# A change to a kernel

A Trainium2 kernel in Tile. Each change is traced through the code before it is run; then its result is given, and at the end why.

## The inputs

From the reference program:

~~~python
D_MODEL = 2048
BATCH = 1
SEQ = 256
DEPTH = 1
DEC_BATCH = 8
DEC_SEQ = 8
PAST_LEN = 1024
PAGE_SIZE = 128
D_CONV = D_MODEL // 2
CONV_WIDTH = 3
HEAD_DIM = 64
N_HEADS = (D_MODEL // 2) // HEAD_DIM
N_KV_HEADS = N_HEADS // 4
GROUP = N_HEADS // N_KV_HEADS
D_ATTN = N_HEADS * HEAD_DIM
D_KV = N_KV_HEADS * HEAD_DIM
WINDOW = 128
NUM_BUCKETS = 32
MAX_DISTANCE = 128
D_FF = -(-8 * D_MODEL // (3 * 256)) * 256
EPS = 1e-6
SPLIT_SIZES = (D_CONV, D_CONV, D_CONV, D_ATTN, D_KV, D_KV, D_MODEL, D_MODEL)
D_IN_PROJ = 3 * D_CONV + D_ATTN + 2 * D_KV + 2 * D_MODEL
kernel_name = 'hybrid_shortconv_swa_sink_decoder_step'
_drawn_inputs = setup_inputs
def setup_inputs(seed: int = 0) -> dict:
    key = jax.random.key(seed)
    ks = jax.random.split(key, 20)
    f32 = jnp.float32
    wc = min(WINDOW, PAST_LEN)
    def nrm(k, shape, scale):
        return jax.random.normal(k, shape, f32) * scale
    return {
        'x_prompt': nrm(ks[0], (BATCH, SEQ, D_MODEL), 1.0),
        'x_sample': nrm(ks[1], (DEC_BATCH, DEC_SEQ, D_MODEL), 1.0),
        'cache_k': nrm(ks[2], (DEPTH, DEC_BATCH, wc, N_KV_HEADS, HEAD_DIM), 1.0),
        'cache_v': nrm(ks[3], (DEPTH, DEC_BATCH, wc, N_KV_HEADS, HEAD_DIM), 1.0),
        'state_conv': nrm(ks[4], (DEPTH, DEC_BATCH, CONV_WIDTH - 1, D_CONV), 1.0),
        'rel_bias': nrm(ks[5], (NUM_BUCKETS, N_HEADS), 0.5),
        'w_in': nrm(ks[6], (DEPTH, D_MODEL, D_IN_PROJ), D_MODEL ** -0.5),
        'w_conv': nrm(ks[7], (DEPTH, CONV_WIDTH, D_CONV), CONV_WIDTH ** -0.5),
        'w_conv_out': nrm(ks[8], (DEPTH, D_CONV, D_MODEL), D_CONV ** -0.5),
        'sinks': nrm(ks[9], (DEPTH, N_HEADS), 0.5),
        'w_attn_out': nrm(ks[10], (DEPTH, D_ATTN, D_MODEL), D_ATTN ** -0.5),
        'w_o': nrm(ks[11], (DEPTH, D_MODEL, D_MODEL), D_MODEL ** -0.5),
        'g_mix': 1.0 + nrm(ks[12], (DEPTH, D_MODEL), 0.02),
        'g_ffn': 1.0 + nrm(ks[13], (DEPTH, D_MODEL), 0.02),
        'w_gate': nrm(ks[14], (DEPTH, D_MODEL, D_FF), D_MODEL ** -0.5),
        'w_up': nrm(ks[15], (DEPTH, D_MODEL, D_FF), D_MODEL ** -0.5),
        'w_down': nrm(ks[16], (DEPTH, D_FF, D_MODEL), D_FF ** -0.5),
        'g_final': 1.0 + nrm(ks[17], (D_MODEL,), 0.02),
    }
def setup_inputs(seed=0):
    import zlib
    import numpy as np
    out = dict(_drawn_inputs(seed))
    spreads = {}
    factors = {'sinks': 8.0, 'g_ffn': 4.149, 'g_final': 2.825}
    for name, (base, spread) in spreads.items():
        noise = np.random.default_rng([zlib.crc32(name.encode()), seed]).standard_normal(out[name].shape)
        drawn = base * np.exp(spread * noise) if base else spread * noise
        out[name] = __import__('jax').numpy.asarray(drawn.astype(out[name].dtype))
    for name, factor in factors.items():
        out[name] = (out[name] * factor).astype(out[name].dtype)
    return out
~~~

## The kernel

This version passes the check below.

~~~python
import math
from contextlib import ExitStack
import concourse.bass as bass
import concourse.tile as tile
from concourse import mybir
from concourse._compat import with_exitstack
F32 = mybir.dt.float32
F32R = mybir.dt.float32r
AF = mybir.ActivationFunctionType
ALU = mybir.AluOpType
AX = mybir.AxisListType
PSUM = bass.MemoryType.PSUM
D = 2048
TP, NB, TS = 256, 8, 8
T = TP + NB * TS
DC = 1024
NH, NKV, HD, GRP = 16, 4, 64, 4
DKV = NKV * HD
WIN = 128
NBK = 32
FF = 5632
EPS = 1e-6
NEG = -1.0e30
P = 128
KC = D // P
CW = 256
KT = 4
O_B, O_C, O_H, O_Q = 0, DC, 2 * DC, 3 * DC
O_K = O_Q + NH * HD
O_V = O_K + DKV
O_GC = O_V + DKV
O_GA = O_GC + D
EL = 384
TOK = [(0, 128), (128, 128), (256, 64)]
@with_exitstack
def hybrid_layer(ctx: ExitStack, tc: tile.TileContext, a: dict, o: list):
    nc = tc.nc
    y_p, y_s, nk_p, nv_p, ncv_p, nk_s, nv_s, ncv_s = o
    w_in = a["w_in"][0]
    w_co = a["w_conv_out"][0]
    w_ao = a["w_attn_out"][0]
    w_o = a["w_o"][0]
    w_g = a["w_gate"][0]
    w_u = a["w_up"][0]
    w_d = a["w_down"][0]
    cst = ctx.enter_context(tc.tile_pool(name="cst", bufs=1))
    wp = ctx.enter_context(tc.tile_pool(name="wp", bufs=3))
    wk = ctx.enter_context(tc.tile_pool(name="wk", bufs=2))
    acc = ctx.enter_context(tc.tile_pool(name="acc", bufs=4, space=PSUM))
    aux = ctx.enter_context(tc.tile_pool(name="aux", bufs=4, space=PSUM))
    dr = ctx.enter_context(tc.tile_pool(name="dr", bufs=1, space=bass.MemoryType.DRAM))
    def ps_acc(name):
        return acc.tile([P, 512], F32, tag="acc", name=name)
    def ps_aux(name):
        return aux.tile([P, 512], F32, tag="aux", name=name)
    uid = [0]
    def u(s):
        uid[0] += 1
        return f"{s}_{uid[0]}"
    def after(*marks):
        es = ExitStack()
        for m in marks:
            es.enter_context(tc.issue_after(m.ins))
        return es
    UL = TP + 2 + NB * (TS + 2)
    def tmp(tag, name):
        return wk.tile([P, UL], F32, tag=tag, name=u(name))
    def raw_tile():
        return wp.tile([P, KT, CW], F32, tag="wraw", name=u("wraw"), bufs=4)
    def part_tiles():
        hi = wp.tile([P, KT, CW], F32R, tag="whi", name=u("whi"), bufs=3)
        lo = wp.tile([P, KT, CW], F32R, tag="wlo", name=u("wlo"), bufs=3)
        return hi, lo
    def split_to(hi, lo, src):
        last["hi"] = nc.scalar.activation(hi, src, AF.Copy)
        last["lo"] = nc.vector.tensor_sub(lo, src, hi.bitcast(F32))
    def load_cols(w, k0, n, c0, behind=()):
        raw = raw_tile()
        nc.sync.dma_start(
            raw[:, :n, :],
            w[k0 * P:(k0 + n) * P, c0:c0 + CW].rearrange("(k p) n -> p k n", p=P),
        )
        hi, lo = part_tiles()
        with after(*behind):
            split_to(hi[:, :n, :], lo[:, :n, :], raw[:, :n, :])
        return hi, lo
    side_work = [None]
    pending = []
    last = {}
    def tick():
        if side_work[0] is not None:
            with after(*last.values()):
                next(side_work[0], None)
    def product(load, nk, xh, xl, name, tiles=None, loaded=None, before=None, late=None):
        ps = [ps_acc(u(name)) for _ in range(2)]
        k0 = 0
        for n in tiles or [min(KT, nk - k) for k in range(0, nk, KT)]:
            hi, lo = load(k0, n)
            if loaded:
                loaded()
            order = [(k, c) for k in range(n) for c in range(2)]
            if k0 + n == nk:
                order.sort(key=lambda kc: kc[1])
            for k, c in order:
                kc = k0 + k
                if before and c == 0:
                    before(kc)
                if late and k0 + n == nk and (k, c) == (2, 1):
                    late(ps)
                for i, (w, x) in enumerate(((hi, xh), (hi, xl), (lo, xh))):
                    last["mm"] = nc.tensor.matmul(
                        ps[c][:, :T], w[:, k, c * P:(c + 1) * P], x(kc),
                        start=(kc == 0 and i == 0), stop=(kc == nk - 1 and i == 2),
                    )
            k0 += n
            while pending:
                with after(last["lo"]):
                    pending.pop(0)()
            tick()
        return ps
    def flip(ap):
        *rest, (step, n) = ap.ap
        return bass.AP(ap.tensor, ap.offset + (n - 1) * step, [*rest, (-step, n)])
    ident = cst.tile([P, P], F32, name="ident")
    nc.gpsimd.memset(ident, 0.0)
    ident_in = nc.gpsimd.affine_select(
        out=ident, in_=ident, compare_op=ALU.not_equal, fill=1.0, base=0, pattern=[[-1, P]],
        channel_multiplier=1,
    )
    ones = cst.tile([P, P], F32, name="ones")
    nc.vector.memset(ones, 1.0)
    busy = cst.tile([P, 512], mybir.dt.bfloat16, name="busy")
    nc.vector.memset(busy, 1.0)
    vecs = cst.tile([P, 56], F32, name="vecs")
    g_mix = vecs[:, 0:16]
    g_ffn = vecs[:, 16:32]
    wcv = vecs[:, 32:56]
    st_sb = cst.tile([P, 8, 2 * NB], F32, name="st_sb")
    sink_bc = cst.tile([P, NH], F32, name="sink_bc")
    nsink = cst.tile([P, NH], F32, name="nsink")
    sink_s = cst.tile([P, 1], F32, name="sink_s")
    bias_s = cst.tile([P, WIN + TS], F32, name="bias_s")
    blk = cst.tile([64, NB], F32, name="blk")
    rb = cst.tile([P, T], F32, name="rb")
    rbsq = cst.tile([P, T], F32, name="rbsq")
    rbq = cst.tile([P, T], F32, name="rbq")
    def rstd_of(ss, shape, name, pool, out=None):
        v = pool.tile(shape, F32, tag=f"rs_v{shape[1]}", name=u(name))
        nc.vector.tensor_scalar(v, ss, 1.0 / D, EPS, op0=ALU.mult, op1=ALU.add)
        return inv_root(v, shape, name, pool, out)
    def inv_root(v, shape, name, pool, out=None):
        s = pool.tile(shape, F32, tag=f"rs_s{shape[1]}", name=u(name))
        r = pool.tile(shape, F32, tag=f"rs_r{shape[1]}", name=u(name))
        last["root"] = nc.scalar.activation(s, v, AF.Sqrt)
        nc.vector.reciprocal(r, s)
        nc.vector.scalar_tensor_tensor(s, r, -0.5, r, op0=ALU.mult, op1=ALU.mult)
        nc.vector.tensor_mul(s, s, v)
        out = r if out is None else out
        last["inv"] = nc.vector.scalar_tensor_tensor(out, s, 1.5, r, op0=ALU.add, op1=ALU.mult)
        return out
    xp = ctx.enter_context(tc.tile_pool(name="xp", bufs=1))
    xh_t = xp.tile([P, KC, T], F32R, tag="xh", name="xh_t")
    xl_t = xp.tile([P, KC, T], F32R, tag="xl", name="xl_t")
    hT = xp.tile([P, KC, T], F32, name="hT")
    e_scr = dr.tile([NH, EL], F32, name="e_scr")
    def xh(kc):
        return xh_t[:, kc, :]
    def xl(kc):
        return xl_t[:, kc, :]
    def in_pair(c0, name, **kw):
        return product(lambda k0, n: load_cols(w_in, k0, n, c0), KC, xh, xl, name, **kw)
    zp = ExitStack()
    zz = zp.enter_context(tc.tile_pool(name="zz", bufs=1, side="right"))
    qs = zz.tile([P, 2, NB, GRP * TS], F32, name="qs")
    kT = zz.tile([P, 2, T], F32, name="kT")
    vT = zz.tile([P, 2, T], F32, name="vT")
    vn = [zz.tile([P, DKV], F32, name=f"vn{t}") for t in range(3)]
    sp = ExitStack()
    st = sp.enter_context(tc.tile_pool(name="st", bufs=1))
    vrow = st.tile([56, P], F32, name="vrow")
    xs = [st.tile([P, D], F32, name=f"x{t}") for t in range(3)]
    nc.vector.memset(xs[2][64:, :], 0.0)
    XB = [2, 2, 4, 4, 4]
    def x_load(i):
        cs = slice(sum(XB[:i]) * P, sum(XB[:i + 1]) * P)
        for t, (t0, tn) in enumerate(TOK):
            src = a["x_prompt"][0, t0:t0 + tn, :] if t < 2 else a["x_sample"].flatten_outer_dims()
            eng = nc.scalar if (i, t) in ((0, 1), (0, 2), (1, 2)) else nc.sync
            eng.dma_start(xs[t][:tn, cs], src[:, cs])
    nc.scalar.dma_start(vrow[0:16, :], a["g_mix"][0].rearrange("(k p) -> k p", p=P))
    x_load(0)
    wm = ps_aux("wm")
    for _ in range(9):
        nc.tensor.matmul(wm, busy[:, :P], busy, start=True, stop=True)
    pv = ps_aux("pv")
    nc.tensor.transpose(pv[:, 0:16], vrow[0:16, :], ident[:16, :16])
    vecs_in = nc.vector.tensor_copy(g_mix, pv[:, 0:16])
    mark = {}
    def x_prep(kc):
        pt = ps_aux(u("pt"))
        with after(*((last["mm"],) if kc > 1 else ())):
            for t in range(3):
                nc.tensor.transpose(pt[:, t * P:(t + 1) * P], xs[t][:, kc * P:(kc + 1) * P], ident)
        m1 = nc.scalar.activation(xh_t[:, kc, :], pt[:, :T], AF.Copy, scale=g_mix[:, kc:kc + 1])
        m2 = nc.vector.scalar_tensor_tensor(
            xl_t[:, kc, :], pt[:, :T], g_mix[:, kc:kc + 1], xh_t[:, kc, :].bitcast(F32),
            op0=ALU.mult, op1=ALU.subtract,
        )
        mark[kc] = (m1, m2)
        nc.vector.tensor_copy(hT[:, kc, :], pt[:, :T])
    CK = 2 * DKV
    def load_kv(k0, n):
        raw = wp.tile([P, KT // 2, CK], F32, tag="wraw", name=u("wraw"), bufs=4)
        nc.sync.dma_start(
            raw[:, :n, :], w_in[k0 * P:(k0 + n) * P, O_K:O_K + CK].rearrange("(k p) n -> p k n", p=P)
        )
        hi = wp.tile([P, KT // 2, CK], F32R, tag="whi", name=u("whi"), bufs=3)
        lo = wp.tile([P, KT // 2, CK], F32R, tag="wlo", name=u("wlo"), bufs=3)
        with after(*((vecs_in,) if k0 == 0 else mark[k0])):
            split_to(hi[:, :n, :], lo[:, :n, :], raw[:, :n, :])
        return hi, lo
    def kv_product(tiles, x_after):
        ps = [ps_acc(u("kv")) for _ in range(4)]
        x_prep(0)
        x_prep(1)
        k0 = 0
        for i, n in enumerate(tiles):
            hi, lo = load_kv(k0, n)
            for b in x_after.get(i, ()):
                x_load(b)
            order = [(k, c) for k in range(n) for c in range(4)]
            if k0 + n == KC:
                order.sort(key=lambda kc: kc[1])
            for k, c in order:
                kc = k0 + k
                if k0 + n == KC and (k, c) == (0, 2):
                    tick()
                if c == 3 and kc + 2 < KC:
                    x_prep(kc + 2)
                for m, (w, x) in enumerate(((hi, xh), (hi, xl), (lo, xh))):
                    with after(*((mark["prb"],) if k0 + n == KC and c == 3 else ())):
                        last["mm"] = nc.tensor.matmul(
                            ps[c][:, :T], w[:, k, c * P:(c + 1) * P], x(kc),
                            start=(kc == 0 and m == 0), stop=(kc == KC - 1 and m == 2),
                        )
            k0 += n
            if k0 < KC:
                tick()
        return ps
    srow = st.tile([2 * NB, DC], F32, name="srow")
    rel = st.tile([NBK, NH], F32, name="rel")
    oh = st.tile([NBK, WIN], F32, name="oh")
    sk = a["sinks"]
    gate = st.tile([P, 1], F32, name="gate")
    def small_loads():
        behind = nc.gpsimd.tensor_copy(gate, xh_t[:, 3, 0:1].bitcast(F32))
        with after(behind):
            nc.gpsimd.dma_start(rel, a["rel_bias"])
            nc.gpsimd.dma_start(oh, a["c_onehot"])
            nc.gpsimd.dma_start(sink_bc, sk[0].partition_broadcast(P))
            nc.gpsimd.dma_start(sink_s, bass.AP(sk.tensor, sk.offset, [[1, NH], [0, TS], [1, 1]]))
            nc.gpsimd.dma_start(vrow[16:32, :], a["g_ffn"][0].rearrange("(k p) -> k p", p=P))
            nc.gpsimd.dma_start(vrow[32:56, :], a["w_conv"][0].rearrange("j (c p) -> (j c) p", p=P))
            nc.gpsimd.dma_start(srow, a["state_conv"][0].rearrange("b j d -> (b j) d"))
            nc.gpsimd.dma_start(blk, a["c_block"])
    ss = st.tile([P, 3, 4], F32, name="ss")
    nc.vector.memset(ss, 0.5)
    def squares(h):
        for t, (t0, tn) in enumerate(TOK):
            junk = wk.tile([P, 512], F32, tag="junk", name=u("junk"), bufs=1)
            nc.scalar.activation(
                junk[:tn, :], xs[t][:tn, h * 512:(h + 1) * 512], AF.Square, accum_out=ss[:tn, t, h:h + 1]
            )
    def start_rest():
        yield
        small_loads()
        yield
        squares(0)
        yield
        yield
        squares(1)
        pw = ps_aux("pw")
        nc.tensor.transpose(pw[:, 0:56], vrow, ident[:56, :56])
        nc.vector.tensor_copy(vecs[:, 16:56], pw[:, 16:56])
        yield
        squares(2)
        nc.vector.tensor_scalar(nsink, sink_bc, -1.0, None, op0=ALU.mult)
        pe_ = ps_aux("pe_")
        nc.tensor.matmul(pe_[:NH, :WIN], rel, oh, start=True, stop=True)
        e_sb = st.tile([NH, EL], F32, name="e_sb")
        nc.vector.memset(e_sb, NEG)
        nc.vector.tensor_copy(e_sb[:, WIN - 1:2 * WIN - 1], pe_[:NH, :WIN])
        nc.gpsimd.dma_start(e_scr, e_sb)
        yield
        squares(3)
        s3 = st.tile([P, 3], F32, name="s3")
        nc.vector.tensor_reduce(s3, ss, axis=AX.X, op=ALU.add)
        pst = ps_aux("pst")
        for c in range(8):
            nc.tensor.transpose(
                pst[:, c * 16:(c + 1) * 16], srow[:, c * P:(c + 1) * P], ident[:16, :16]
            )
        nc.vector.tensor_copy(st_sb.rearrange("p c s -> p (c s)"), pst[:, 0:128])
        nc.gpsimd.dma_start(
            bias_s, bass.AP(e_scr.tensor, e_scr.offset + WIN - TS, [[EL, NH], [1, TS], [1, WIN + TS]])
        )
        yield
        r3 = rstd_of(s3, [P, 3], "r3", st)
        yield
        prb = ps_aux("prb")
        mark["rb"] = prb
        for t, (t0, tn) in enumerate(TOK):
            dg = st.tile([P, P], F32, name=f"dg{t}")
            nc.vector.tensor_scalar(dg[:tn, :tn], ident[:tn, :tn], r3[:tn, t:t + 1], None, op0=ALU.mult)
            mark["prb"] = nc.tensor.matmul(
                prb[:, t0:t0 + tn], ones[:tn, :], dg[:tn, :tn], start=True, stop=True
            )
    side_work[0] = start_rest()
    ps_kv = kv_product([1, 1] + [2] * 7, {0: (1,), 2: (2,), 3: (3,), 4: (4,)})
    for _ in side_work[0]:
        pass
    nc.vector.tensor_copy(rb, mark["rb"][:, :T])
    for c in range(2):
        nc.vector.tensor_mul(kT[:, c, :], ps_kv[c][:, :T], rb)
    for c in range(2):
        nc.vector.tensor_mul(vT[:, c, :], ps_kv[2 + c][:, :T], rb)
    nc.vector.tensor_scalar(rbq, rb, HD ** -0.5, None, op0=ALU.mult)
    nc.vector.tensor_mul(rbsq, rb, rb)
    sp.close()
    yp = ExitStack()
    yy = yp.enter_context(tc.tile_pool(name="yy", bufs=1))
    cv_h = yy.tile([P, 8, T], F32R, name="cv_h")
    cv_l = yy.tile([P, 8, T], F32R, name="cv_l")
    at_h = yy.tile([P, 8, T], F32R, name="at_h")
    at_l = yy.tile([P, 8, T], F32R, name="at_l")
    g18 = yy.tile([P, 8, 2 + 2 * NB], F32, name="g18")
    pr_p = ExitStack()
    pr = pr_p.enter_context(tc.tile_pool(name="pr", bufs=1, side="right"))
    k2h = pr.tile([P, NKV, TP], F32R, name="k2h")
    k2l = pr.tile([P, NKV, TP], F32R, name="k2l")
    def q2(ch, par):
        return (at_h, at_l)[par][:, ch, 0:TP]
    def kv_natural(t):
        t0, tn = TOK[t]
        pk = ps_aux(u("pk"))
        for j in range(2):
            nc.tensor.transpose(pk[:tn, j * P:(j + 1) * P], vT[:, j, t0:t0 + tn], ident)
        if t > 0:
            for j in range(2):
                nc.tensor.transpose(pk[:tn, 256 + j * P:256 + (j + 1) * P], kT[:, j, t0:t0 + tn], ident)
        nc.vector.tensor_copy(vn[t][:tn, :], pk[:tn, 0:DKV])
        if t > 0:
            kn = zz.tile([P, DKV], F32, tag="kn", name=u("kn"), bufs=2)
            nc.vector.tensor_copy(kn[:tn, :], pk[:tn, 256:512])
            if t == 1:
                nc.gpsimd.dma_start(nk_p[0, 0].rearrange("t h d -> t (h d)"), kn)
                nc.gpsimd.dma_start(nv_p[0, 0].rearrange("t h d -> t (h d)"), vn[1])
            else:
                for dst, s in ((nk_s, kn), (nv_s, vn[2])):
                    nc.gpsimd.dma_start(
                        dst[0, :, WIN - TS:WIN].rearrange("b t h d -> b t (h d)"), s[:tn, :]
                    )
    def cache_shift():
        for dst, s in ((nk_s, a["cache_k"]), (nv_s, a["cache_v"])):
            with after(mark["q"]):
                nc.sync.dma_start(
                    dst[0, :, 0:WIN - TS].rearrange("b t h d -> b (t h d)"),
                    s[0, :, TS:WIN].rearrange("b t h d -> b (t h d)"),
                )
    PARTS = ((0, 0, WIN), (1, WIN, 3 * WIN))
    def bias_load(kv, gp):
        bias = pr.tile([P, 2, 2 * WIN], F32, tag="bias", name=u("bias"), bufs=2)
        nc.gpsimd.dma_start(
            bias,
            bass.AP(
                e_scr.tensor, e_scr.offset + (kv * GRP + gp * 2) * EL, [[1, P], [EL, 2], [1, 2 * WIN]]
            ),
        )
        return bias
    def prompt_scores(kv, gp, bias):
        j, par = kv // 2, kv % 2
        s = pr.tile([P, 2, 3 * WIN], F32, tag="s", name=u("s"), bufs=3)
        ps1, ps0 = ps_aux(u("ps1")), ps_aux(u("ps0"))
        for gi in range(2):
            q = q2(j * 4 + gp * 2 + gi, par)
            for m, k in enumerate((k2h, k2l)):
                nc.tensor.matmul(
                    ps1[:, gi * 256:(gi + 1) * 256], q[:, WIN:2 * WIN], k[:, kv, 0:2 * WIN],
                    start=(m == 0), stop=(m == 1),
                )
            for m, k in enumerate((k2h, k2l)):
                nc.tensor.matmul(
                    ps0[:, gi * WIN:(gi + 1) * WIN], q[:, 0:WIN], k[:, kv, 0:WIN],
                    start=(m == 0), stop=(m == 1),
                )
        nc.vector.tensor_add(
            s[:, :, WIN:3 * WIN], ps1.rearrange("p (g k) -> p g k", g=2), flip(bias)
        )
        nc.vector.tensor_add(
            s[:, :, 0:WIN], ps0[:, 0:2 * WIN].rearrange("p (g k) -> p g k", g=2), flip(bias[:, :, 0:WIN])
        )
        return s
    def prompt_softmax(kv, gp, s):
        h0 = kv * GRP + gp * 2
        mx = wk.tile([P, 2, 2], F32, tag="mx", name=u("mx"))
        den = wk.tile([P, 2, 2], F32, tag="den", name=u("den"))
        es = wk.tile([P, 2, 2], F32, tag="es", name=u("es"))
        for i, k0, k1 in PARTS:
            nc.vector.tensor_reduce(mx[:, i, :], s[:, :, k0:k1], axis=AX.X, op=ALU.max)
        nc.vector.scalar_tensor_tensor(
            mx, mx, -1.0, nsink[:, h0:h0 + 2].unsqueeze(1).to_broadcast([P, 2, 2]),
            op0=ALU.mult, op1=ALU.min,
        )
        nc.vector.tensor_add(es, sink_bc[:, h0:h0 + 2].unsqueeze(1).to_broadcast([P, 2, 2]), mx)
        for i, k0, k1 in PARTS:
            for gi in range(2):
                nc.scalar.activation(
                    s[:, gi, k0:k1], s[:, gi, k0:k1], AF.Exp, bias=mx[:, i, gi:gi + 1],
                    accum_out=den[:, i, gi:gi + 1],
                )
        nc.scalar.activation(es, es, AF.Exp)
        return den, es
    def prompt_norm(s, den, es):
        nc.vector.tensor_add(den, den, es)
        nc.vector.reciprocal(den, den)
        for i, k0, k1 in PARTS:
            for gi in range(2):
                nc.vector.tensor_scalar(
                    s[:, gi, k0:k1], s[:, gi, k0:k1], den[:, i, gi:gi + 1], None, op0=ALU.mult
                )
    def prompt_pt(s):
        pt = pr.tile([P, 3, 2 * WIN], F32, tag="pT", name=u("pT"), bufs=4)
        pa, pb = ps_aux(u("pp")), ps_aux(u("pp"))
        for gi in range(2):
            for kb in range(3):
                o0 = (kb % 2) * 256 + gi * WIN
                nc.tensor.transpose(
                    (pa if kb < 2 else pb)[:, o0:o0 + WIN], s[:, gi, kb * WIN:(kb + 1) * WIN], ident
                )
        nc.scalar.activation(pt[:, 0:2, :], pa.rearrange("p (b q) -> p b q", b=2), AF.Copy)
        nc.vector.tensor_copy(pt[:, 2, :], pb[:, 0:256])
        return pt
    def prompt_pv(j, gp, pts):
        po = ps_aux(u("po"))
        steps = ((0, 0, 0, True, True), (1, 0, 1, True, False), (1, 1, 2, False, True))
        for b, t, kb, st_, sp_ in steps:
            for par in range(2):
                kv = j * 2 + par
                nc.tensor.matmul(
                    po[par * 64:(par + 1) * 64, b * 256:(b + 1) * 256],
                    vn[t][:, kv * HD:(kv + 1) * HD], pts[par][:, kb, :], start=st_, stop=sp_,
                )
        src = po.rearrange("p (b g q) -> p g b q", b=2, g=2)
        ch = j * 4 + gp * 2
        dh = at_h[:, ch:ch + 2, 0:TP].rearrange("p g (b q) -> p g b q", b=2)
        dl = at_l[:, ch:ch + 2, 0:TP].rearrange("p g (b q) -> p g b q", b=2)
        nc.scalar.activation(dh, src, AF.Copy)
        nc.vector.tensor_sub(dl, src, dh.bitcast(F32))
    def prompt_attention():
        units = [(j * 2 + par, gp) for j in range(2) for gp in range(2) for par in range(2)]
        bias, sc, sm, pts = {}, {}, {}, {}
        bias[0] = bias_load(*units[0])
        for i in range(len(units) + 3):
            if i < len(units):
                if i + 1 < len(units):
                    bias[i + 1] = bias_load(*units[i + 1])
                sc[i] = prompt_scores(*units[i], bias.pop(i))
                yield
                sm[i] = prompt_softmax(*units[i], sc[i])
            if i >= 3 and (i - 3) % 4 == 3:
                for n in (i - 5, i - 3):
                    kv, gp = units[n]
                    prompt_pv(kv // 2, gp, (pts.pop(n - 1), pts.pop(n)))
            if 0 <= i - 2 < len(units):
                pts[i - 2] = prompt_pt(sc.pop(i - 2))
            yield
            if 0 <= i - 1 < len(units):
                prompt_norm(sc[i - 1], *sm.pop(i - 1))
            if i >= len(units):
                yield
    W2 = WIN + TS
    def sample_attention(sm):
        def keys(b):
            ck = sm.tile([P, DKV], F32, tag="ckv", name=u("ck"), bufs=8)
            nc.gpsimd.dma_start(ck, a["cache_k"][0, b].rearrange("t h d -> t (h d)"))
            return ck
        def keys_t(b, ck):
            kf = sm.tile([P, 2, W2], F32, tag="kf", name=u("kf"), bufs=4)
            pk = ps_aux(u("pck"))
            for j in range(2):
                nc.tensor.transpose(pk[:, j * P:(j + 1) * P], ck[:, j * P:(j + 1) * P], ident)
            nc.scalar.activation(kf[:, :, 0:WIN], pk[:, 0:256].rearrange("p (j k) -> p j k", j=2), AF.Copy)
            nc.scalar.activation(kf[:, :, WIN:W2], kT[:, :, TP + b * TS:TP + (b + 1) * TS], AF.Copy)
            return kf
        s = sm.tile([P, NB, W2], F32, name="s_s")
        cks = {b: keys(b) for b in range(NB)}
        yield
        kfs = {}
        for base in range(0, NB + 3, 3):
            if base > 0:
                ps = ps_aux(u("pss"))
                for b in range(base - 3, min(base, NB)):
                    kf = kfs.pop(b)
                    o0 = (b - base + 3) * W2
                    for kv in range(NKV):
                        j, par = kv // 2, kv % 2
                        rows = slice(par * 64, par * 64 + 64)
                        nc.tensor.matmul(
                            ps[kv * 32:(kv + 1) * 32, o0:o0 + W2], qs[rows, j, b, :], kf[rows, j, :],
                            start=True, stop=True,
                        )
                n = min(base, NB) - base + 3
                nc.vector.tensor_add(
                    s[:, base - 3:base - 3 + n, :], ps[:, 0:n * W2].rearrange("p (b k) -> p b k", b=n),
                    flip(bias_s).unsqueeze(1).to_broadcast([P, n, W2]),
                )
            for b in range(base, min(base + 3, NB)):
                kfs[b] = keys_t(b, cks.pop(b))
            yield
            yield
        def vals(b):
            cv = sm.tile([P, DKV], F32, tag="ckv", name=u("cv"), bufs=8)
            nc.gpsimd.dma_start(cv, a["cache_v"][0, b].rearrange("t h d -> t (h d)"))
            return cv
        cvs = {b: vals(b) for b in range(NB)}
        mx = wk.tile([P, NB], F32, tag="smx", name="smx")
        den = wk.tile([P, NB], F32, tag="sden", name="sden")
        es = wk.tile([P, NB], F32, tag="ses", name="ses")
        nc.vector.tensor_reduce(mx, s, axis=AX.X, op=ALU.max)
        nc.vector.tensor_scalar(mx, mx, sink_s, -1.0, op0=ALU.max, op1=ALU.mult)
        nc.vector.tensor_scalar(es, mx, sink_s, None, op0=ALU.add)
        yield
        for b in range(NB):
            nc.scalar.activation(
                s[:, b, :], s[:, b, :], AF.Exp, bias=mx[:, b:b + 1], accum_out=den[:, b:b + 1]
            )
        nc.scalar.activation(es, es, AF.Exp)
        yield
        nc.vector.tensor_add(den, den, es)
        nc.vector.reciprocal(den, den)
        for b in range(NB):
            nc.vector.tensor_scalar(s[:, b, :], s[:, b, :], den[:, b:b + 1], None, op0=ALU.mult)
        pn = sm.tile([P, NB, TS], F32, name="pnew")
        nc.vector.tensor_copy(pn, s[:, :, WIN:W2])
        yield
        ptw = sm.tile([P, NB * P], F32, name="ptw")
        for h in range(2):
            pp = ps_aux(u("spp"))
            for i in range(4):
                nc.tensor.transpose(pp[:, i * P:(i + 1) * P], s[:, h * 4 + i, 0:WIN], ident)
            nc.scalar.activation(ptw[:, h * 512:(h + 1) * 512], pp, AF.Copy)
        pp = ps_aux(u("spn"))
        nc.tensor.transpose(pp[:64, 0:P], pn.rearrange("p b k -> p (b k)"), ident)
        pns = sm.tile([64, P], F32, name="pns")
        nc.vector.tensor_copy(pns, pp[:64, 0:P])
        ptn = sm.tile([64, NB, P], F32, name="ptn")
        nc.vector.tensor_tensor(
            ptn, pns.unsqueeze(1).to_broadcast([64, NB, P]), blk.unsqueeze(2).to_broadcast([64, NB, P]),
            op=ALU.mult,
        )
        yield
        yield
        pos = [ps_aux(u("spo")) for _ in range(2)]
        for j in range(2):
            for par in range(2):
                kv = j * 2 + par
                nc.tensor.matmul(
                    pos[j][par * 64:(par + 1) * 64, 0:256].rearrange("p (b r) -> p b r", b=NB),
                    vn[2][:64, kv * HD:(kv + 1) * HD], ptn[:, :, kv * 32:(kv + 1) * 32],
                    start=True, stop=False,
                )
        for b in range(NB):
            cv = cvs.pop(b)
            for j in range(2):
                for par in range(2):
                    kv = j * 2 + par
                    nc.tensor.matmul(
                        pos[j][par * 64:(par + 1) * 64, b * 32:(b + 1) * 32],
                        cv[:, kv * HD:(kv + 1) * HD], ptw[:, b * P + kv * 32:b * P + (kv + 1) * 32],
                        start=False, stop=(b == NB - 1),
                    )
            if b % 4 == 3:
                yield
        for j in range(2):
            src = pos[j][:, 0:256].rearrange("p (b g t) -> p g b t", b=NB, g=GRP)
            dh = at_h[:, j * 4:j * 4 + 4, TP:T].rearrange("p g (b t) -> p g b t", b=NB)
            dl = at_l[:, j * 4:j * 4 + 4, TP:T].rearrange("p g (b t) -> p g b t", b=NB)
            nc.scalar.activation(dh, src, AF.Copy)
            nc.vector.tensor_sub(dl, src, dh.bitcast(F32))
        yield
    def keys_twice():
        for kv in range(NKV):
            j, r0 = kv // 2, kv % 2 * 64
            src = kT[r0:r0 + 64, j, 0:TP]
            for o0 in (r0, 64 - r0):
                nc.scalar.activation(k2h[o0:o0 + 64, kv, :], src, AF.Copy)
            for o0 in (r0, 64 - r0):
                nc.vector.tensor_sub(k2l[o0:o0 + 64, kv, :], src, k2h[r0:r0 + 64, kv, :].bitcast(F32))
            yield
    def kv_work():
        for t in range(3):
            kv_natural(t)
            yield
        cache_shift()
        yield
        yield from keys_twice()
    def attention():
        yield from prompt_attention()
        pr_p.close()
        with tc.tile_pool(name="sm", bufs=1, side="right") as sm:
            yield from sample_attention(sm)
    def load_q(j, gp):
        def load(k0, n):
            raw = raw_tile()
            for two in range(2):
                c0 = O_Q + j * 512 + two * 256 + gp * P
                mark["q"] = nc.sync.dma_start(
                    raw[:, :n, two * P:(two + 1) * P],
                    w_in[k0 * P:(k0 + n) * P, c0:c0 + P].rearrange("(k p) n -> p k n", p=P),
                )
            hi, lo = part_tiles()
            for g in range(2):
                src = raw[:, :n, :].rearrange("p k (two g d) -> p k two g d", two=2, g=2)[:, :, :, g]
                dst = [
                    w[:, :n, g * P:(g + 1) * P].rearrange("p k (two d) -> p k two d", two=2) for w in (hi, lo)
                ]
                split_to(dst[0], dst[1], src)
            return hi, lo
        return load
    def q_out(j, gp, ps):
        for c in range(2):
            g = gp * 2 + c
            t = tmp("ta", "qt")[:, :TP]
            nc.vector.tensor_mul(t, ps[c][:, :TP], rbq[:, :TP])
            for par in range(2):
                r0, o0 = par * 64, 64 - par * 64
                q = q2(j * 4 + g, par)
                nc.scalar.activation(q[r0:r0 + 64], t[r0:r0 + 64], AF.Copy)
                nc.vector.tensor_sub(q[o0:o0 + 64], t[r0:r0 + 64], q[r0:r0 + 64].bitcast(F32))
            nc.vector.tensor_mul(
                qs[:, j, :, g * TS:(g + 1) * TS], ps[c][:, TP:T].rearrange("p (b t) -> p b t", b=NB),
                rbq[:, TP:T].rearrange("p (b t) -> p b t", b=NB),
            )
    side_work[0] = kv_work()
    for j in range(2):
        for gp in range(2):
            ps = product(load_q(j, gp), KC, xh, xl, "q")
            pending.append(lambda j=j, gp=gp, ps=ps: q_out(j, gp, ps))
    side_work[0] = attention()
    for cp in range(4):
        c_sb = []
        ps = in_pair(O_C + cp * CW, "C")
        for c in range(2):
            t = tmp("ta", "csb")
            nc.vector.tensor_mul(t[:, :T], ps[c][:, :T], rbsq)
            c_sb.append(t)
        ps = in_pair(O_H + cp * CW, "H")
        conv = []
        for c in range(2):
            ch = cp * 2 + c
            ue = tmp("tb", "ue")
            us = ue[:, TP + 2:UL].rearrange("p (b t) -> p b t", b=NB)
            nc.gpsimd.memset(ue[:, 0:2], 0.0)
            nc.gpsimd.tensor_copy(us[:, :, 0:2], st_sb[:, ch, :].rearrange("p (b j) -> p b j", b=NB))
            nc.vector.tensor_mul(ue[:, 2:TP + 2], ps[c][:, :TP], c_sb[c][:, :TP])
            nc.vector.tensor_mul(
                us[:, :, 2:], ps[c][:, TP:T].rearrange("p (b t) -> p b t", b=NB),
                c_sb[c][:, TP:T].rearrange("p (b t) -> p b t", b=NB),
            )
            nc.gpsimd.tensor_copy(g18[:, ch, 0:2], ue[:, TP:TP + 2])
            nc.gpsimd.tensor_copy(g18[:, ch, 2:].rearrange("p (b j) -> p b j", b=NB), us[:, :, TS:])
            cv = tmp("tc", "cv")
            n = UL - 2
            nc.scalar.activation(cv[:, :n], ue[:, 0:n], AF.Copy, scale=wcv[:, ch:ch + 1])
            for jj in (1, 2):
                nc.vector.scalar_tensor_tensor(
                    cv[:, :n], ue[:, jj:jj + n], wcv[:, jj * 8 + ch:jj * 8 + ch + 1], cv[:, :n],
                    op0=ALU.mult, op1=ALU.add,
                )
            cs = cv[:, TP + 2:UL].rearrange("p (b t) -> p b t", b=NB)[:, :, 0:TS]
            nc.gpsimd.tensor_tensor(cv[:, :TP], cv[:, :TP], rb[:, :TP], op=ALU.mult)
            nc.gpsimd.tensor_tensor(cs, cs, rb[:, TP:T].rearrange("p (b t) -> p b t", b=NB), op=ALU.mult)
            conv.append((cv, cs))
        ps = in_pair(O_B + cp * CW, "B")
        for c in range(2):
            ch = cp * 2 + c
            cv, cs = conv[c]
            t = tmp("td", "bc")
            nc.vector.tensor_mul(t[:, :TP], ps[c][:, :TP], cv[:, :TP])
            nc.vector.tensor_mul(
                t[:, TP:T].rearrange("p (b t) -> p b t", b=NB),
                ps[c][:, TP:T].rearrange("p (b t) -> p b t", b=NB), cs,
            )
            split_to(cv_h[:, ch, :], cv_l[:, ch, :], t[:, :T])
    left = sum(1 for _ in side_work[0])
    assert left == 0, left
    side_work[0] = None
    zp.close()
    mp_ = ExitStack()
    mm = mp_.enter_context(tc.tile_pool(name="mm", bufs=1, side="right"))
    m_h = mm.tile([P, KC, T], F32R, name="m_h")
    m_l = mm.tile([P, KC, T], F32R, name="m_l")
    n18 = mm.tile([2 + 2 * NB, DC], F32, name="n18")
    def conv_state():
        for h in range(2):
            pg = ps_aux(u("pg"))
            for i in range(4):
                nc.tensor.transpose(pg[:18, i * P:(i + 1) * P], g18[:, h * 4 + i, :], ident)
            nc.vector.tensor_copy(n18[:, h * 512:(h + 1) * 512], pg[:18, :])
            yield
        nc.gpsimd.dma_start(ncv_p[0, 0], n18[0:2, :])
        nc.gpsimd.dma_start(ncv_s[0].rearrange("b j d -> (b j) d"), n18[2:18, :])
        yield
    side_work[0] = conv_state()
    def load_ao(c0):
        def load(k0, n):
            j = k0 // KT
            raw = raw_tile()
            for par in range(2):
                r0 = (2 * j + par) * GRP * HD
                nc.sync.dma_start(
                    raw[par * 64:(par + 1) * 64, :, :],
                    w_ao[r0:r0 + GRP * HD, c0:c0 + CW].rearrange("(g d) n -> d g n", d=HD),
                )
            hi, lo = part_tiles()
            split_to(hi, lo, raw)
            return hi, lo
        return load
    for mp in range(8):
        c0 = mp * CW
        sg = {}
        for nm, off, tag in (("gc", O_GC, "ta"), ("ga", O_GA, "tb")):
            ps = in_pair(off + c0, nm)
            for c in range(2):
                t = tmp(tag, nm)[:, :T]
                nc.vector.tensor_mul(t, ps[c][:, :T], rb)
                nc.scalar.activation(t, t, AF.Sigmoid)
                sg[nm, c] = t
        ps = product(
            lambda k0, n: load_cols(w_co, k0, n, c0), 8,
            lambda k: cv_h[:, k, :], lambda k: cv_l[:, k, :], "yc",
        )
        for c in range(2):
            nc.vector.tensor_mul(sg["gc", c], ps[c][:, :T], sg["gc", c])
        ps = product(
            load_ao(c0), 8, lambda k: at_h[:, k, :], lambda k: at_l[:, k, :], "ya",
        )
        for c in range(2):
            t = sg["ga", c]
            nc.vector.tensor_mul(t, ps[c][:, :T], t)
            nc.vector.tensor_add(t, t, sg["gc", c])
            split_to(m_h[:, mp * 2 + c, :], m_l[:, mp * 2 + c, :], t)
    yp.close()
    hp = ctx.enter_context(tc.tile_pool(name="hp", bufs=1))
    hacc = hp.tile([P, T], F32, name="hacc")
    rb2 = hp.tile([P, T], F32, name="rb2")
    hh_t = xp.tile([P, KC, T], F32R, tag="xh", name="hh_t")
    hl_t = xp.tile([P, KC, T], F32R, tag="xl", name="hl_t")
    for mp in range(8):
        c0 = mp * CW
        ps = product(
            lambda k0, n: load_cols(w_o, k0, n, c0), KC,
            lambda k: m_h[:, k, :], lambda k: m_l[:, k, :], "wo",
        )
        for c in range(2):
            k = mp * 2 + c
            nc.vector.tensor_add(hT[:, k, :], ps[c][:, :T], hT[:, k, :])
            nc.scalar.activation(hh_t[:, k, :], hT[:, k, :], AF.Copy, scale=g_ffn[:, k:k + 1])
            nc.vector.scalar_tensor_tensor(
                hl_t[:, k, :], hT[:, k, :], g_ffn[:, k:k + 1], hh_t[:, k, :].bitcast(F32),
                op0=ALU.mult, op1=ALU.subtract,
            )
            if k == 0:
                nc.gpsimd.tensor_tensor(hacc, hT[:, k, :], hT[:, k, :], op=ALU.mult)
            else:
                t = tmp("tc", "sq")[:, :T]
                nc.gpsimd.tensor_tensor(t, hT[:, k, :], hT[:, k, :], op=ALU.mult)
                nc.gpsimd.tensor_tensor(hacc, hacc, t, op=ALU.add)
    mp_.close()
    fp = ctx.enter_context(tc.tile_pool(name="fp", bufs=1))
    op = ctx.enter_context(tc.tile_pool(name="op", bufs=1))
    FH = (24, 20)
    for half in range(2):
        f0 = 0 if half == 0 else FH[0]
        nf = FH[half]
        a_t = fp.tile([P, nf, 2 * T + half * TS * NB], F32R, tag="at", name=u("a_t"))
        a_h, a_l = a_t[:, :, 0:T], a_t[:, :, T + half * TS * NB:]
        for fpair in range(nf // 2):
            c0 = (f0 + fpair * 2) * P
            psg = product(
                lambda k0, n: load_cols(w_g, k0, n, c0), KC,
                lambda k: hh_t[:, k, :], lambda k: hl_t[:, k, :], "fg",
            )
            if half == 0 and fpair == 0:
                pss = ps_aux("pss2")
                nc.tensor.matmul(pss[:, :T], ones, hacc, start=True, stop=True)
                rstd_of(pss[:, :T], [P, T], "r2", hp, out=rb2)
            gs = []
            for c in range(2):
                t, t2 = tmp("ta", "gs")[:, :T], tmp("tb", "sg")[:, :T]
                nc.vector.tensor_mul(t, psg[c][:, :T], rb2)
                last["sig"] = nc.scalar.activation(t2, t, AF.Sigmoid)
                nc.vector.tensor_mul(t, t, t2)
                nc.vector.tensor_mul(t, t, rb2)
                gs.append(t)
            psu = product(
                lambda k0, n: load_cols(w_u, k0, n, c0), KC,
                lambda k: hh_t[:, k, :], lambda k: hl_t[:, k, :], "fu",
            )
            for c in range(2):
                nc.vector.tensor_mul(gs[c], psu[c][:, :T], gs[c])
                f = fpair * 2 + c
                split_to(a_h[:, f, :], a_l[:, f, :], gs[c])
                if half == 1:
                    nc.vector.tensor_sub(
                        a_t[:, f, T:T + TS * NB], gs[c][:, TP:T], a_h[:, f, TP:T].bitcast(F32)
                    )
        if half == 1:
            ya = xp.tile([P, 2, D], F32, tag="xh", name="ya")
            yb = xp.tile([P, 2 * D + DC], F32, tag="xl", name="yb")
            y_sb = [ya[:, 0, :], ya[:, 1, :], yb[:, 0:D]]
            gfb = yb[:, D:2 * D]
            yo = yb[64:P, 2 * D:]
            nc.gpsimd.dma_start(gfb, a["g_final"].partition_broadcast(P))
            NSQ = KC - 1
            ssf = op.tile([P, 3, NSQ], F32, name="ssf")
            nc.vector.memset(ssf, 1.0)
            def row_squares(t, i, src):
                tn, n = TOK[t][1], src.shape[-1]
                jk = tmp("td", "jk")
                nc.scalar.activation(jk[:tn, :n], src, AF.Square, accum_out=ssf[:tn, t, i:i + 1])
            def to_rows(k):
                pt = ps_aux(u("fa"))
                dst = [pt[:tn, t * P:(t + 1) * P] for t, (t0, tn) in enumerate(TOK)]
                for t, (t0, tn) in enumerate(TOK):
                    nc.tensor.transpose(dst[t], hT[:, k, t0:t0 + tn], ident)
                return dst
            warm = op.tile([P, 1], F32, name="warm")
            with after(last["sig"]):
                nc.scalar.activation(warm, ones[:, 0:1], AF.Sqrt)
            def rows_so_far():
                for k in (KC - 2, KC - 1):
                    for t, src in enumerate(to_rows(k)):
                        nc.vector.tensor_copy(y_sb[t][:TOK[t][1], k * P:(k + 1) * P], src)
        for mp in range(8 if half == 0 else 7):
            c0 = mp * CW
            ps = product(
                lambda k0, n: load_cols(w_d, f0 + k0, n, c0), nf,
                lambda k: a_h[:, k, :], lambda k: a_l[:, k, :], "dn",
            )
            for c in range(2):
                k = mp * 2 + c
                nc.vector.tensor_add(hT[:, k, :], hT[:, k, :], ps[c][:, :T])
            if half == 1:
                pc = [to_rows(mp * 2 + c) for c in range(2)]
                for c in range(2):
                    k = mp * 2 + c
                    ks = slice(k * P, (k + 1) * P)
                    for t in range(3):
                        row_squares(t, k, pc[c][t])
                    for t, (t0, tn) in enumerate(TOK):
                        nc.vector.tensor_mul(y_sb[t][:tn, ks], pc[c][t], gfb[:tn, ks])
                if mp == 0:
                    rows_so_far()
    nf = FH[1]
    e0 = (KC - 2) * P
    es = slice(e0, D)
    s14 = op.tile([P, 3], F32, name="s14")
    nc.vector.tensor_reduce(s14, ssf[:, :, 0:NSQ - 1], axis=AX.X, op=ALU.add)
    nc.vector.tensor_scalar(s14, s14, 1.0 / D, EPS, op0=ALU.mult, op1=ALU.add)
    held = []
    for j in range(nf // KT):
        raw = raw_tile()
        nc.sync.dma_start(
            raw, w_d[(FH[0] + j * KT) * P:(FH[0] + (j + 1) * KT) * P, es].rearrange("(k p) n -> p k n", p=P)
        )
        if j < 2:
            hi = op.tile([P, KT, CW], F32R, name=f"ehi{j}")
            lo = op.tile([P, KT, CW], F32R, name=f"elo{j}")
        else:
            hi, lo = part_tiles()
        split_to(hi, lo, raw)
        held.append((hi, lo))
    def row_product(t):
        ps = ps_acc(u("dr"))
        t0, tn = TOK[t]
        for k in range(nf):
            wh, wl = (w[:, k % KT, :] for w in held[k // KT])
            if t < 2:
                xhk, xlk = a_h[:, k, t0:t0 + tn], a_l[:, k, t0:t0 + tn]
                ms = ((xhk, wh), (xlk, wh), (xhk, wl))
            else:
                both = a_t[:, k, t0:t0 + 2 * tn]
                ms = ((both, wh), (both, wl))
            for m, (x, w) in enumerate(ms):
                nc.tensor.matmul(
                    ps[:, :CW], x, w, start=(k == 0 and m == 0), stop=(k == nf - 1 and m == len(ms) - 1)
                )
        return ps
    def finish_row(t, ps):
        tn = TOK[t][1]
        y = y_sb[t][:tn, es]
        nc.vector.tensor_add(y, ps[:tn, :CW], y)
        if t == 2:
            nc.vector.tensor_add(y, ps[tn:2 * tn, :CW], y)
        row_squares(t, NSQ - 1, y)
        v = op.tile([P, 1], F32, name=u("vf"))
        nc.vector.scalar_tensor_tensor(
            v, ssf[:, t, NSQ - 1:NSQ], 1.0 / D, s14[:, t:t + 1], op0=ALU.mult, op1=ALU.add
        )
        return inv_root(v, [P, 1], "rf", op)
    for t in range(3):
        tn = TOK[t][1]
        y = y_sb[t]
        r = finish_row(t, row_product(t))[:tn]
        gl = gfb[:tn, es]
        if t < 2:
            out = y_p[0, t * P:(t + 1) * P, :]
            nc.scalar.activation(y[:, 0:DC], y[:, 0:DC], AF.Copy, scale=r)
            nc.vector.tensor_scalar(y[:, DC:e0], y[:, DC:e0], r, None, op0=ALU.mult)
            nc.vector.scalar_tensor_tensor(y[:, es], y[:, es], r, gl, op0=ALU.mult, op1=ALU.mult)
            nc.sync.dma_start(out[:, 0:DC], y[:, 0:DC])
            nc.sync.dma_start(out[:, DC:D], y[:, DC:D])
        else:
            out = y_s.flatten_outer_dims()
            nc.scalar.activation(yo[:, 0:e0 - DC], y[:tn, DC:e0], AF.Copy, scale=r)
            h = DC // 2
            nc.vector.tensor_scalar(y[:tn, 0:h], y[:tn, 0:h], r, None, op0=ALU.mult)
            nc.sync.dma_start(out[:, 0:h], y[:tn, 0:h])
            nc.vector.scalar_tensor_tensor(yo[:, e0 - DC:], y[:tn, es], r, gl, op0=ALU.mult, op1=ALU.mult)
            nc.scalar.dma_start(out[:, DC:D], yo)
            nc.vector.tensor_scalar(y[:tn, h:DC], y[:tn, h:DC], r, None, op0=ALU.mult)
            nc.sync.dma_start(out[:, h:DC], y[:tn, h:DC])
_INS = ['x_prompt', 'x_sample', 'cache_k', 'cache_v', 'state_conv', 'rel_bias', 'w_in', 'w_conv',
        'w_conv_out', 'sinks', 'w_attn_out', 'w_o', 'g_mix', 'g_ffn', 'w_gate', 'w_up', 'w_down', 'g_final']
_OUTS = [(1, TP, D), (NB, TS, D), (1, 1, WIN, NKV, HD), (1, 1, WIN, NKV, HD), (1, 1, 2, DC),
         (1, NB, WIN, NKV, HD), (1, NB, WIN, NKV, HD), (1, NB, 2, DC)]
def _bucket(dist):
    half = NBK // 2
    if dist < half:
        return dist
    return min(half + int(math.log(dist / half) / math.log(WIN / half) * (NBK - half)), NBK - 1)
def kernel(**inputs):
    import numpy as _np
    import concourse.bacc as _bacc
    import concourse.tile as _tile
    from concourse import mybir as _mybir
    from concourse.bass_utils import run_bass_kernel_spmd as _run
    onehot = _np.zeros((NBK, WIN), _np.float32)
    for c in range(WIN):
        onehot[_bucket(c), c] = 1.0
    block = _np.zeros((64, NB), _np.float32)
    for r in range(64):
        block[r, r // TS] = 1.0
    nc = _bacc.Bacc("TRN2", target_bir_lowering=False, num_devices=1)
    arrays, args, outs = {}, {}, []
    for name, v in [(n, inputs[n]) for n in _INS] + [("c_onehot", onehot), ("c_block", block)]:
        v = _np.ascontiguousarray(v)
        arrays[f"in_{name}_dram"] = v
        args[name] = nc.dram_tensor(f"in_{name}_dram", v.shape, _mybir.dt.from_np(v.dtype), kind="ExternalInput").ap()
    for i, shape in enumerate(_OUTS):
        outs.append(nc.dram_tensor(f"out_{i}_dram", shape, F32, kind="ExternalOutput").ap())
    with _tile.TileContext(nc) as tc:
        hybrid_layer(tc, args, outs)
    r = _run(nc, [arrays], core_ids=[0])
    return tuple(r.results[0][f"out_{i}_dram"] for i in range(len(_OUTS)))
~~~

## The check

Each version is built for the chip and then run in the instruction-level simulator with its race detector on. The run must end, and the outputs must be finite and agree with the reference within bounds. A version can fail by a data race, a semaphore race, a deadlock, NaN or inf, wrong values, a read of memory that it has not written, or a refusal by the build. The simulator fills memory that was never written with NaN and refuses most reads of bytes that still belong to an earlier tile. Tile gives a tile its slot at its first write; tiles of one tag take their slots in the order in which the code first writes them, while other ready work may be reordered; a deadlock over slots is found when the kernel is built.

## Change 1, to the kernel above

~~~diff
--- before.py
+++ after.py
@@ -817,10 +817,9 @@
                     )
         if half == 1:
             ya = xp.tile([P, 2, D], F32, tag="xh", name="ya")
-            yb = xp.tile([P, 2 * D + DC], F32, tag="xl", name="yb")
-            y_sb = [ya[:, 0, :], ya[:, 1, :], yb[:, 0:D]]
-            gfb = yb[:, D:2 * D]
-            yo = yb[64:P, 2 * D:]
+            yb = xp.tile([P, 2, D], F32, tag="xl", name="yb")
+            y_sb = [ya[:, 0, :], ya[:, 1, :], yb[:, 0, :]]
+            gfb = yb[:, 1, :]
             nc.gpsimd.dma_start(gfb, a["g_final"].partition_broadcast(P))
             NSQ = KC - 1
             ssf = op.tile([P, 3, NSQ], F32, name="ssf")
@@ -838,10 +837,6 @@
             warm = op.tile([P, 1], F32, name="warm")
             with after(last["sig"]):
                 nc.scalar.activation(warm, ones[:, 0:1], AF.Sqrt)
-            def rows_so_far():
-                for k in (KC - 2, KC - 1):
-                    for t, src in enumerate(to_rows(k)):
-                        nc.vector.tensor_copy(y_sb[t][:TOK[t][1], k * P:(k + 1) * P], src)
         for mp in range(8 if half == 0 else 7):
             c0 = mp * CW
             ps = product(
@@ -860,8 +855,6 @@
                         row_squares(t, k, pc[c][t])
                     for t, (t0, tn) in enumerate(TOK):
                         nc.vector.tensor_mul(y_sb[t][:tn, ks], pc[c][t], gfb[:tn, ks])
-                if mp == 0:
-                    rows_so_far()
     nf = FH[1]
     e0 = (KC - 2) * P
     es = slice(e0, D)
@@ -884,6 +877,11 @@
     def row_product(t):
         ps = ps_acc(u("dr"))
         t0, tn = TOK[t]
+        for c in range(2):
+            nc.tensor.matmul(
+                ps[:tn, c * P:(c + 1) * P], hT[:, KC - 2 + c, t0:t0 + tn], ident,
+                start=c == 0, stop=False, is_transpose=True,
+            )
         for k in range(nf):
             wh, wl = (w[:, k % KT, :] for w in held[k // KT])
             if t < 2:
@@ -893,44 +891,38 @@
                 both = a_t[:, k, t0:t0 + 2 * tn]
                 ms = ((both, wh), (both, wl))
             for m, (x, w) in enumerate(ms):
-                nc.tensor.matmul(
-                    ps[:, :CW], x, w, start=(k == 0 and m == 0), stop=(k == nf - 1 and m == len(ms) - 1)
-                )
+                nc.tensor.matmul(ps[:, :CW], x, w, start=False, stop=(k == nf - 1 and m == len(ms) - 1))
         return ps
     def finish_row(t, ps):
         tn = TOK[t][1]
-        y = y_sb[t][:tn, es]
-        nc.vector.tensor_add(y, ps[:tn, :CW], y)
+        y = ps[:tn, :CW]
         if t == 2:
+            y = y_sb[t][:tn, es]
+            nc.vector.tensor_copy(y, ps[:tn, :CW])
             nc.vector.tensor_add(y, ps[tn:2 * tn, :CW], y)
         row_squares(t, NSQ - 1, y)
         v = op.tile([P, 1], F32, name=u("vf"))
         nc.vector.scalar_tensor_tensor(
             v, ssf[:, t, NSQ - 1:NSQ], 1.0 / D, s14[:, t:t + 1], op0=ALU.mult, op1=ALU.add
         )
-        return inv_root(v, [P, 1], "rf", op)
-    for t in range(3):
+        return y, inv_root(v, [P, 1], "rf", op)
+    gl = gfb[:, es]
+    for t in (0, 2, 1):
         tn = TOK[t][1]
-        y = y_sb[t]
-        r = finish_row(t, row_product(t))[:tn]
-        gl = gfb[:tn, es]
-        if t < 2:
-            out = y_p[0, t * P:(t + 1) * P, :]
-            nc.scalar.activation(y[:, 0:DC], y[:, 0:DC], AF.Copy, scale=r)
-            nc.vector.tensor_scalar(y[:, DC:e0], y[:, DC:e0], r, None, op0=ALU.mult)
-            nc.vector.scalar_tensor_tensor(y[:, es], y[:, es], r, gl, op0=ALU.mult, op1=ALU.mult)
-            nc.sync.dma_start(out[:, 0:DC], y[:, 0:DC])
-            nc.sync.dma_start(out[:, DC:D], y[:, DC:D])
-        else:
-            out = y_s.flatten_outer_dims()
-            nc.scalar.activation(yo[:, 0:e0 - DC], y[:tn, DC:e0], AF.Copy, scale=r)
-            h = DC // 2
-            nc.vector.tensor_scalar(y[:tn, 0:h], y[:tn, 0:h], r, None, op0=ALU.mult)
-            nc.sync.dma_start(out[:, 0:h], y[:tn, 0:h])
-            nc.vector.scalar_tensor_tensor(yo[:, e0 - DC:], y[:tn, es], r, gl, op0=ALU.mult, op1=ALU.mult)
-            nc.scalar.dma_start(out[:, DC:D], yo)
-            nc.vector.tensor_scalar(y[:tn, h:DC], y[:tn, h:DC], r, None, op0=ALU.mult)
-            nc.sync.dma_start(out[:, h:DC], y[:tn, h:DC])
+        y = y_sb[t][:tn]
+        yl, r = finish_row(t, row_product(t))
+        r = r[:tn]
+        out = y_p[0, t * P:(t + 1) * P, :] if t < 2 else y_s.flatten_outer_dims()
+        a0 = 1024 if t < 1 else 256
+        b0 = 1024
+        nc.vector.tensor_scalar(y[:, 0:a0], y[:, 0:a0], r, None, op0=ALU.mult)
+        nc.scalar.activation(y[:, b0:e0], y[:, b0:e0], AF.Copy, scale=r)
+        nc.sync.dma_start(out[:, 0:a0], y[:, 0:a0])
+        if a0 < b0:
+            nc.vector.tensor_scalar(y[:, a0:b0], y[:, a0:b0], r, None, op0=ALU.mult)
+            nc.sync.dma_start(out[:, a0:b0], y[:, a0:b0])
+        nc.vector.scalar_tensor_tensor(y[:, es], yl, r, gl[:tn], op0=ALU.mult, op1=ALU.mult)
+        nc.sync.dma_start(out[:, b0:D], y[:, b0:D])
 _INS = ['x_prompt', 'x_sample', 'cache_k', 'cache_v', 'state_conv', 'rel_bias', 'w_in', 'w_conv',
         'w_conv_out', 'sinks', 'w_attn_out', 'w_o', 'g_mix', 'g_ffn', 'w_gate', 'w_up', 'w_down', 'g_final']
 _OUTS = [(1, TP, D), (NB, TS, D), (1, 1, WIN, NKV, HD), (1, 1, WIN, NKV, HD), (1, 1, 2, DC),
~~~

### Trace

1. The diff, in order.
 - Tail buffers: `yb` becomes `[P, 2, D]` in tag `xl`. `y_sb[2]` is `yb[:, 0, :]`, `gfb` is `yb[:, 1, :]`, and `yo` goes.
 - `rows_so_far` and its call at `mp == 0` go. It used `aux` banks and columns `es` of `y_sb`.
 - `row_product`: two `is_transpose=True` matmuls of `hT[:, KC - 2 + c, ...]` go into `ps[:tn, ...]` (tag `acc`), with `start=c == 0`. All later matmuls have `start=False`.
 - `finish_row`: `y` is the PSUM slice for t 0 and 1. For t 2 it is a copy plus an add. It returns `y, r`.
 - Final loop: order (0, 2, 1), new column cuts `a0`, `b0`, `e0`, all stores on `nc.sync`.

2. Space and shape of `yb`. It takes 2·2048·4 = 16384 bytes per partition. The `xl` slot is sized by `[16, 320]` four-byte elements, 20480 bytes. It fits, and the tile is smaller than before (5120·4 = 20480). `gfb` is written in full by the broadcast DMA before use. `yo` has no reader left in the new loop.

3. Does removing `rows_so_far` leave columns `es` (1792 to 2047) of `y_sb` unwritten at a read? For t = 0, `yl` is `ps[:128, :256]`, and `scalar_tensor_tensor(y[:, es], yl, ...)` writes those columns before the `out[:, b0:D]` store. For t = 2, `tensor_copy(y, ps[:tn, :CW])` writes them before the add reads them. Columns 0 to 1791 come from the seven `mp` trips (mp = 0 gives 0:256, mp = 3 gives 768:1024, mp = 6 gives 1536:1792). Nothing unwritten is read there.

4. The residual source. `hT[:, 14, :]` and `hT[:, 15, :]` receive the half 0 sum at `mp = 7`. In half 1 the loop stops at `mp = 6`, so both still hold residual plus half 0, which is the value the old copies took. The operand is `[128, tn]` float32, the identity is `[128, 128]` float32, and the output is `[tn, 128]` float32. These match what `to_rows` transposes. How the builder treats `is_transpose=True` given straight to `matmul` is not printed.

5. Written bits for t = 0, first trip. The c = 0 transpose has `start=True` and M = 128. The Trainium skill's PSUM page gives the zero region as the whole 2 KiB bank times the 32-partition quadrants that are written, here all four. It sets the bits of columns 0..127. For c = 1, `start=False`, columns 128..255 are clear, so the write overwrites and sets bits; the page says an fp32 transpose does set them. The matmuls k = 0, m = 0 through k = 19, m = 2 then add to `ps[:, 0:256]` on 128 partitions. Result: residual plus product. TensorE writes land in issue order, so the sequence holds. t = 1 is identical with t0 = 128.

6. The same question for t = 2, where tn = 64 and t0 = 256. The transposes write `ps[:64, 0:128]` with start, then `ps[:64, 128:256]`. The cleared quadrants are ⌈64/32⌉ = 2, partitions 0 to 63. The products use `both = a_t[:, k, 256:384]`, 128 columns: `a_h` tokens 256..319, then the extra 64 low parts at T..T+64. Their output is `ps[:, :CW]` on partitions 0 to 127, `start=False`. What clears partitions 64 to 127 of this bank? The old line had `start=(k == 0 and m == 0)` on that 128-partition matmul, which cleared all four quadrants. In the new text only the 64-partition transpose carries a start flag. Nothing in this tile clears quadrants 2 and 3.

7. What the bits and bytes of quadrants 2 and 3 are. Tag `acc` has four banks. The last tiles before the tail are the `dn` pairs of mp 0..6, fourteen tiles, then `dr` for t = 0, then `dr` for t = 2. Four slots hold recent tiles from `dn` of mp = 5 and 6 when the tail starts, so `dr` for t = 2 takes a bank last used by a `dn` tile. Each `dn` product wrote `ps[c][:, :T]`, columns 0 to 319, on all 128 partitions. Its start matmul and its 59 followers left the bits set on columns 0..319 of every quadrant. VectorE reads change no bits.
 So k = 0, m = 0 of t = 2 finds the bits of partitions 64..127, columns 0..255 set, and adds to the old `dn` sums. All 40 matmuls keep adding; the old sum stays.

8. Following it to an output. `finish_row(2, ps)` runs `tensor_copy(y, ps[:64, :CW])`, which is correct, then `tensor_add(y, ps[64:128, :CW], y)`. The upper half should be `a_l` times the high weights plus `a_l` times the low weights, a tiny correction. It holds that plus a 64 by 256 block of a feed-forward down product for other channels. That is finite and of the size of the feed-forward output itself, not of a rounding term. It enters `row_squares(2, 14, y)`, so `r` shifts for whole sample rows, and it enters `y[:, es]`, so columns 1792..2047 of `y_s` are wrong outright.

9. Could the matmul itself count as a refused read of another tile's bytes? VectorE reads the upper half only after this tile's own matmuls wrote it. The only touch of the old bytes is the accumulate inside PSUM, which is governed by the written bits. Whether the simulator applies its ownership test to an accumulate is not shown. NaN would need those bytes to be unwritten, but `dn` wrote them.

10. Remaining places.
 - `scalar_tensor_tensor(y[:, es], yl, r, gl[:tn], ...)` has at most one PSUM tensor, and `r` is a pointer scalar in SBUF.
 - `row_squares` reads PSUM on ScalarE and writes 256 of 338 columns of `jk`, which is legal. ScalarE and VectorE both read `ps`, but the VectorE read needs `r`, which depends on the ScalarE sum, so they cannot collide.
 - Column cover: for t = 0, 0:1024, 1024:1792 and 1792:2048. For t = 1 and 2, 0:256, 256:1024, 1024:1792 and 1792:2048. Every store follows its writers through tile dependencies.
 - `ssf[:, t, 14]` is still written before `v` reads it; `s14` still sums 14 entries.
 - The `acc` slot of t = 1, third in the new order, frees without need of a later tile. No cycle over slots appears.

11. Weighing. One fault is certain on every schedule: in the t = 2 row product no start flag covers partitions 64 to 127, so an earlier down product is added into the sample rows. Nothing earlier stops the build or the run on the printed lines. The forecast is finite, wrong `y_s`. A refusal of the stale accumulate as another tile's data is the lesser possibility.

Verdict before the run: it gives wrong values (chance of passing: 7 in 100).

### Result

The version read memory that it had not written, or went out of bounds.

~~~text
RuntimeError: Attempt to read data for psum tensor dr_2029_16356 (id: 330) accessed memory that's potentially conflicting with
  - dn_1964_15885 (line 53, id: 322)
~~~

## Trying a fix

Steps 6 and 7 found it. Counting `u()` calls makes `dr_2029` the `t == 2` tile and `dn_1964` the second tile of `mp == 5`, whose slot it takes. Partitions 64 to 127 need their own start before the products; only `t == 2` lacks one.

~~~diff
--- before.py
+++ after.py
@@ -883,4 +883,8 @@
                 start=c == 0, stop=False, is_transpose=True,
             )
+        if t == 2:
+            nc.tensor.matmul(
+                ps[tn:2 * tn, :CW], ident[:tn, tn:2 * tn], hT[:tn, 0, :CW], start=True, stop=False
+            )
         for k in range(nf):
             wh, wl = (w[:, k % KT, :] for w in held[k // KT])
~~~

`ident[:64, 64:128]` is all zeros, so the new matmul writes zeros to `ps[64:128, 0:256]`. Its start clears only quadrants 2 and 3, leaving the transposed residual below intact. Every product then adds onto bytes this tile wrote. The sample attention already mixes such a 64-row start at partition 64 with 128-row accumulation. No space is added. The risk left is a later fault in the new stores or in the residual sum for `t == 2`. Chance of passing: 87 in 100.

The patched version passed the check.

The run confirms that a write and start on partitions 64 to 127 before the products ends the refusal; it does not separate the start from the zeros written with it. The sample attention is only a partial precedent: its 128 rows are the contraction rows, and its accumulating matmuls write the same 64 partitions as their start, whereas here the products span partitions started by two different matmuls. The patch cures the fault, though the patched version was not run on a chip. It keeps the whole change at the price of one extra matmul for t = 2. The tiles of t 0 and 1 need no mending, since their transposes span all 128 partitions.

## Why change 1 failed

By the PSUM page of the Trainium skill, a start clears the written bits of the bank only in the quadrants that its matmul writes. Where a bit stays set, a matmul without a start adds, and so here reads what the slot's former tile left.

In the passing kernel, `start=(k == 0 and m == 0)` stood on the 128-partition product itself and protected these rows. A chip would be harmed: by the same page it accumulates and raises no error (not run).

The trace in hindsight. Steps 6 and 7 found the cause, and their counts hold: 2 quadrants cleared, 59 followers of a start in `dn` (20 × 3 matmuls), 40 matmuls for t = 2.

Step 9 asked the right question and stopped short. It set the old bytes aside as "governed by the written bits" and left open whether the ownership test applies to an accumulate. The check's own text refuses "most reads of bytes that still belong to an earlier tile", and step 7 had already said that the first product "adds to the old `dn` sums". An add needs the old value, so it is such a read. By the order of the code it comes before `finish_row` and before any output is compared.

Step 11 was therefore wrong that "Nothing earlier stops the build or the run on the printed lines", and it ranked the outcomes in the wrong order: a verdict of wrong values needs a run that reaches its end, and this one stops in `row_product(2)`. Step 8's wrong `y_s` describes what a chip would produce, not what the simulator reports.

To carry over. When the start flag moves to a matmul with a smaller output, compare its 32-partition quadrants with those of every later `start=False` matmul in the tile. In a quadrant that no start in the tile covers, the later matmul adds to the former tile's data wherever the written bits are still set and the tile has not itself written those bytes first (a memset to 0.0, say), and this simulator refuses that as a read before any values are compared.
